# A change to a kernel

A Trainium2 kernel in raw Bass. Each change is traced through the code before it is run; then its result is given, and at the end why.

## The inputs

From the reference program:

~~~python
D_MODEL = 1024
BATCH = 1
SEQ = 1024
DEPTH = 1
DEC_BATCH = 8
DEC_SEQ = 8
PAST_LEN = 1024
PAGE_SIZE = 128
HEAD_DIM = 64
NSA_HEADS = 8
NSA_KV_HEADS = 2
NSA_GROUP = NSA_HEADS // NSA_KV_HEADS
NSA_W = NSA_HEADS * HEAD_DIM
NSA_KV_W = NSA_KV_HEADS * HEAD_DIM
CMP_LEN = 32
CMP_STRIDE = 16
CMP_HID = 128
SLC_BLOCK = 64
SLC_TOPK = 16
WINDOW = 512
RET_HEADS = 4
RET_W = RET_HEADS * HEAD_DIM
RET_CHUNK = 64
MEM_HEADS = 4
MEM_W = MEM_HEADS * HEAD_DIM
N_MEM = 256
MIX_W = NSA_W + RET_W + MEM_W
IN_SIZES = (NSA_W, 2 * NSA_KV_W, 2 * NSA_KV_W, 2 * NSA_KV_W, 3 * NSA_HEADS, NSA_W, RET_W, RET_W, RET_W, RET_W, MEM_W, MEM_W)
IN_W = 2 * NSA_W + 6 * NSA_KV_W + 3 * NSA_HEADS + 4 * RET_W + 2 * MEM_W
Q_BLOCK = 128
ROPE_BASE = 10000.0
EPS = 1e-6
NEG_INF = -1e30
SCALE = HEAD_DIM ** -0.5
kernel_name = 'hymba_nsa_retention_decoder_step'
_drawn_inputs = setup_inputs
def setup_inputs(seed: int = 0) -> dict:
    key = jax.random.key(seed)
    ks = jax.random.split(key, 24)
    f32 = jnp.float32
    nrm = lambda k, s, sc: jax.random.normal(k, s, f32) * sc
    n_pages = PAST_LEN // PAGE_SIZE
    n_used = DEC_BATCH * n_pages
    n_pool = n_used + n_used // 4
    wb = min(WINDOW, PAST_LEN)
    page_table = jax.random.permutation(ks[8], n_pool)[:n_used].reshape(DEC_BATCH, n_pages).astype(jnp.int32)
    return {
        'x_prompt': nrm(ks[0], (BATCH, SEQ, D_MODEL), 1.0),
        'mem_prompt': nrm(ks[1], (BATCH, N_MEM, D_MODEL), 1.0),
        'x_sample': nrm(ks[2], (DEC_BATCH, DEC_SEQ, D_MODEL), 1.0),
        'cache_nsa_cmp': nrm(ks[3], (DEPTH, n_pool, PAGE_SIZE, 2, NSA_KV_HEADS, HEAD_DIM), 1.0),
        'cache_nsa_slc': nrm(ks[4], (DEPTH, n_pool, PAGE_SIZE, 2, NSA_KV_HEADS, HEAD_DIM), 1.0),
        'cache_nsa_win': nrm(ks[5], (DEPTH, DEC_BATCH, wb, 2, NSA_KV_HEADS, HEAD_DIM), 1.0),
        'state_ret': nrm(ks[6], (DEPTH, DEC_BATCH, RET_HEADS, HEAD_DIM, HEAD_DIM), 1.0),
        'cache_mem': nrm(ks[7], (DEPTH, DEC_BATCH, N_MEM, 2, MEM_HEADS, HEAD_DIM), 1.0),
        'page_table': page_table,
        'ln_mix': 1.0 + nrm(ks[9], (DEPTH, D_MODEL), 0.05),
        'w_in': nrm(ks[10], (DEPTH, D_MODEL, IN_W), D_MODEL ** -0.5),
        'cmp_pe': nrm(ks[11], (DEPTH, 2, CMP_LEN, HEAD_DIM), 0.1),
        'cmp_w1': nrm(ks[12], (DEPTH, 2, CMP_LEN * HEAD_DIM, CMP_HID), (CMP_LEN * HEAD_DIM) ** -0.5),
        'cmp_b1': nrm(ks[13], (DEPTH, 2, CMP_HID), 0.02),
        'cmp_w2': nrm(ks[14], (DEPTH, 2, CMP_HID, HEAD_DIM), CMP_HID ** -0.5),
        'ret_gn': 1.0 + nrm(ks[15], (DEPTH, RET_W), 0.05),
        'ln_mem': 1.0 + nrm(ks[16], (DEPTH, D_MODEL), 0.05),
        'w_mem_kv': nrm(ks[17], (DEPTH, D_MODEL, 2 * MEM_W), D_MODEL ** -0.5),
        'w_out': nrm(ks[18], (DEPTH, MIX_W, D_MODEL), MIX_W ** -0.5),
        'ln_final': 1.0 + nrm(ks[19], (D_MODEL,), 0.05),
    }
def setup_inputs(seed=0):
    import zlib
    import numpy as np
    out = dict(_drawn_inputs(seed))
    spreads = {}
    factors = {'cache_nsa_cmp': 2.764,
     'cache_nsa_slc': 4.878,
     'cmp_pe': 5.637,
     'cmp_b1': 8.0,
     'ret_gn': 4.299,
     'cache_mem': 3.24}
    for name, (base, spread) in spreads.items():
        noise = np.random.default_rng([zlib.crc32(name.encode()), seed]).standard_normal(out[name].shape)
        drawn = base * np.exp(spread * noise) if base else spread * noise
        out[name] = jnp.asarray(drawn.astype(out[name].dtype))
    for name, factor in factors.items():
        out[name] = (out[name] * factor).astype(out[name].dtype)
    return out
~~~

## The kernel

This version passes the check below. Parts that the changes do not touch are left out, as marked.

~~~python
import numpy as np
import concourse.bass as bass
from concourse import mybir
F32 = mybir.dt.float32
F32R = mybir.dt.float32r
BF16 = mybir.dt.bfloat16
I32 = mybir.dt.int32
ALU = mybir.AluOpType
ACT = mybir.ActivationFunctionType
AX = mybir.AxisListType
D = 1024
T = 1024
NDB, DS = 8, 8
NS_TOK = NDB * DS
PAST, PAGE, NPOOL = 1024, 128, 80
NPG = PAST // PAGE
HD = 64
QT = T // 128
NT = QT + 1
NM = 256
WIN = 512
# ... lines 22 to 25 left out
NEG = -1e30
# ... lines 27 to 35 left out
def constants():
    f = np.float32
    c = {}
    c["c_ident"] = np.eye(128, dtype=f)
# ... lines 40 to 48 stand in the diff
    for p in range(4):
# ... lines 50 to 56 stand in the diff
    n = np.concatenate([np.arange(T) % 128, np.tile(np.arange(DS), NDB)]) + 1
    ang = pos.astype(f)[:, None] * inv[None, :]
    cs, sn = np.cos(ang).astype(np.float64), np.sin(ang).astype(np.float64)
    dq = SCALE * np.exp(LOG_G[None, :] * n[:, None])
    dk = np.exp(-LOG_G[None, :] * n[:, None])
    dd = np.concatenate([dq, dk], axis=1)
# ... lines 63 to 70 left out
    selb = [(r // 8 == v) for v in range(8)]
    c["c_col"] = np.stack(dec + selkv + selh + selb + [rs], axis=1).astype(f)
    c["c_sum"] = ((r[:, None] // 32 == r[None, :] // 32) & (rs[:, None] == rs[None, :])).astype(f)
# ... lines 74 to 81 stand in the diff
    def __call__(self, name, shape, dt=F32):
        size = int(np.prod(shape[1:])) * (2 if dt == BF16 else 4)
        t = self.nc.alloc_sbuf_tensor_at(self.tag + name, shape, dt, offset=self.at)
        self.at += (size + 31) // 32 * 32
        return t
class Link:
    def __init__(self, eng, sem):
        self.eng, self.sem, self.n = eng, sem, 0
    def do(self, ins):
        self.n += 1
        ins.then_inc(self.sem, 1)
    def wait(self):
        self.eng.wait_ge(self.sem, self.n)
    def step(self, ins):
        self.do(ins)
        self.wait()
def build(nc, io):
    BASE = (nc.sbuf_base + 63) // 64 * 64
    LIMIT = nc.sbuf_usable_end
    sem = {}
    def S(name):
        if name not in sem:
            sem[name] = nc.alloc_semaphore(name)
        return sem[name]
    hD = nc.dram_tensor("h_scratch", [T + NS_TOK, INW], F32, kind="Internal").ap()
# ... lines 107 to 116 left out
    w_n = [n for _, _, n in CHUNKS]
    new_mem = io["new_mem"][0, 0].rearrange("m a h d -> m (a h d)")
    fix = Region(nc, BASE, "f_")
    NCOL = T + NS_TOK + 2 * 128
    xhi = fix("xhi", [128, KT, NCOL + NS_TOK], F32R)
# ... lines 122 to 131 stand in the diff
    oc_end = fix.at
    small = fix("small", [128, 160])
    rowi = [fix(f"rowi{i}", [128, NDB // 2], I32) for i in range(2)]
    rowf = fix("rowf", [128, NDB // 2])
    arena = fix.at
    WMAX = 280
    HST = 4
# ... lines 139 to 149 left out
    psum = nc.alloc_psum_tensor("psum", [128, 8 * 512], F32)
# ... lines 151 to 197 left out
    NNB = 6
# ... lines 199 to 201 left out
    rp = Region(nc, arena, "p_")
    split_at = rp.at
    QA = [rp(f"QA{i}", [128, 12, 128], F32R) for i in range(2)]
    qb1_at = rp.at
    rp.at += 12 * 128 * 4
# ... lines 207 to 214 stand in the diff
    gt = [rp(f"gt{i}", [128, 24]) for i in range(2)]
    pt_at = rp.at
    PTs = [rp(f"PT{i}", [128, 512]) for i in range(NPT0)]
    assert rp.at >= z_at, (rp.at, z_at)
    qd1_at = rp.at
    qd1 = rp("qd1", [128, 12, 128])
    mraw = nc.alloc_sbuf_tensor_at("pk_mraw", [128, M_W], F32, offset=qd1_at)
# ... lines 222 to 228 stand in the diff
    v_at = rp.at
    V = rp("V", [128, 2, QT, 128])
    KM = rp("KM", [128, 4, NM], F32R)
    VM = rp("VM", [128, 2, 256])
    rk = Region(nc, rp.at, "pk_")
# ... lines 234 to 239 left out
    ru = Region(nc, BASE, "s_")
# ... lines 241 to 245 left out
    ru.at = wg_at + 4 * 2 * 512 * 4
# ... lines 247 to 250 left out
    KTw = ru("KTw", [128, 2, WIN])
    KTn = ru("KTn", [128, 2, NS_TOK])
    QP = ru("QP", [128, NDB, 64])
    QM = ru("QM", [128, 2, NDB, 32])
    PC = ru("PC", [128, 64])
    pw_at = ru.at
    PW = ru("PW", [128, WIN + 64])
    PM = nc.alloc_sbuf_tensor_at("s_PM", [128, NM], F32, offset=pw_at)
    ps_at = ru.at
    PSl = ru("PSl", [128, PAST + 64])
# ... lines 261 to 272 left out
    OSp = [ru(f"OSp{i}", [128, 3, HD]) for i in range(2)]
    pp = ru("pp", [128, 64])
    sc = ru("sc", [128, 2, 14])
    sel = ru("sel", [128, 16])
    smx, snb, ssm, rs3 = ru("smx", [128, 10]), ru("snb", [128, 8]), ru("ssm", [128, 10]), ru("rs3", [128, 3])
# ... lines 278 to 283 stand in the diff
    rd = Region(nc, BASE, "d_")
    dwraw = [rd(f"wraw{i}", [128, 4, 512]) for i in range(2)]
    dwhi = [rd(f"whi{i}", [128, KT, 512], F32R) for i in range(2)]
# ... lines 287 to 301 left out
    BLOCKS = [(pair[j], g) for pair in PAIRS for j, g in ((0, 0), (0, 1), (1, 0), (1, 1), (0, 2), (1, 2), (1, 3), (1, 4), (0, 3), (0, 4))]
    UNITS = [(i, l) for i, g in BLOCKS for l in (range(4 * g, 4 * g + 4) if g < 4 else (16, 17))]
# ... lines 304 to 309 left out
    TILES = [6, 1, 0, 7, 5, 2, 3, 4]
    par = {i: k % 2 for k, i in enumerate(TILES)}
# ... lines 312 to 326 left out
    MEM_CHUNKS = (6, 14)
# ... lines 328 to 444 left out
        at = (KT if CHUNKS[e[1]][0] else 0) + k
        return gcol[:, at:at + 1]
    def split_hi(act, e, halves):
        for half in halves:
# ... lines 449 to 454 left out
            raw, hi, _ = split_views(e, half)
# ... lines 456 to 460 left out
    def split_lo(dve, e, halves):
        for half in halves:
# ... lines 463 to 465 left out
            if e[0] == "w":
                for k in range(4):
                    dve.wait_ge(S("w_hi"), before + k + 1)
                    ins = nc.vector.scalar_tensor_tensor(out=lo[:, k], in0=raw[:, k], scalar=split_gain(e, 4 * half + k), in1=hi[:, k].bitcast(F32), op0=ALU.mult, op1=ALU.subtract)
# ... lines 470 to 486 left out
        ch, cl = tile_col(t) + (NS_TOK if t > QT else 0), tile_col(t) - (NS_TOK if t > QT else 0)
# ... lines 488 to 497 left out
        at = tile_col(n) + (NS_TOK if n > QT and dst is xhi or n == QT and dst is xlo else -NS_TOK if n > QT else 0)
        return (xhi if n == QT else dst)[:, 4 * g:4 * g + 4, at:at + tile_rows(n)]
    def sp_trunk(sp):
# ... lines 501 to 511 left out
        for what, n in b_steps:
# ... lines 513 to 534 left out
            elif what == "load_r":
                load_r(sp, n)
                if n == 2:
                    sp.wait_ge(S("r_zero"), 2)
                    for i in range(4):
                        pr, par = i // 2, i % 2
# ... lines 541 to 547 left out
            elif what == "r_s_out":
                sp.wait_ge(S("r_ns"), 4)
                for i in range(4):
                    pr, par = i // 2, i % 2
# ... lines 552 to 581 left out
    def pool_trunk(pool):
        ch = Link(pool, S("r_pool"))
# ... lines 584 to 595 left out
        for what, n in b_steps:
# ... lines 597 to 612 left out
            elif what == "ev":
# ... lines 614 to 622 left out
                dst = new_mem[128 * (t - NT):128 * (t - NT) + 128, c:c + w] if j in MEM_CHUNKS else hD[128 * t:128 * t + r, c:c + w]
# ... lines 624 to 674 left out
    def pe_trunk(pe):
# ... lines 676 to 719 left out
        def second(idx):
# ... lines 721 to 727 left out
            nb = 2 if u < NDB // 2 else 1
# ... lines 729 to 819 left out
    def act_trunk(act):
        act.dma_start(ident[:], io["c_ident"]).then_inc(S("ident_in"), 16)
# ... lines 822 to 830 left out
        for what, n in b_steps:
            if what == "ss":
# ... lines 833 to 836 left out
                nc.scalar.activation(xsq[0:r, :], xraw[n % NX][0:r, :], ACT.Square, accum_out=small[0:r, n:n + 1]).then_inc(S("x_ss"), 1)
# ... lines 838 to 843 left out
            elif what == "rrow":
                act.wait_ge(S("c_kv"), kv_count(NIDX - 1))
                for g in range(2):
                    act.wait_ge(S("rrow_tr"), g + 1)
                    nc.scalar.activation(rrow[:, 512 * g:512 * g + 512], bank(4 + g), ACT.Copy, scale=SCALE).then_inc(S("rrow"), 1)
            elif what in ("split_a", "split_b"):
                split_hi(act, n, (int(what == "split_b"),))
            elif what == "table":
                act.wait_ge(S("r_done"), 2 * NT)
                nc.scalar.activation(small[:, 152:153], ident[:, 0:1], ACT.Exp).then_inc(S("p_table"), 1)
            elif what == "ev" and by_act(proj_jobs[n][0]):
                j, t = proj_jobs[n]
                src, dst = job_out(n), hst[n % HST][0:tile_rows(t)]
# ... lines 857 to 864 left out
                if j == NCH - 1:
                    nc.scalar.activation(dst[:, 0:256], src, ACT.Copy, scale=rstd(t)).then_inc(S("h_evac_act"), 1)
                elif j == 5:
                    nc.scalar.activation(dst[:, 0:256], src[:, 0:256], ACT.Copy, scale=rstd(t)).then_inc(S("h_part"), 1)
                    nc.scalar.activation(dst[:, 256:280], src[:, 256:280], ACT.Sigmoid, scale=rstd(t)).then_inc(S("h_evac_act"), 1)
                else:
                    nc.scalar.activation(dst[:, 0:256], src, ACT.Silu, scale=rstd(t)).then_inc(S("h_evac_act"), 1)
            elif what == "tr":
                if n >= 2:
                    act.wait_ge(S("c_mm"), n - 1)
                if n < 8:
# ... lines 876 to 878 left out
                    dst, src = pe_views(n, cthi)
                    nc.scalar.copy(dst, src).then_inc(S("c_peh"), 1)
                act.wait_ge(S("c_tr"), n + 1)
                dst, src = ct_views(n, cthi)
                nc.scalar.copy(dst, src).then_inc(S("c_hi"), 1)
            elif what == "gelu":
# ... lines 885 to 892 left out
                nc.scalar.activation(hid[n % 2][:, 0:m, 0:63], bank(6, 64 * m).rearrange("p (g c) -> p g c", c=64)[:, :, 0:63],
                                     ACT.Gelu_apprx_tanh, bias=small[:, 64 + v:65 + v]).then_inc(S("c_gelu"), 1)
            elif what == "sec" and n == NIDX - 2:
                act.wait_ge(S("c_l2"), n + 1)
                for kv in range(2):
                    rows = slice(64 * kv, 64 * kv + 64)
                    nc.scalar.copy(KCp[rows, kv, :], psum[rows, 512 * 7:512 * 7 + 64]).then_inc(S("c_kcp_hi"), 1)
# ... lines 900 to 910 left out
            elif what == "qtr":
                act.wait_ge(S("p_q0"), 32)
                act.wait_ge(S("w_split"), 2 * len(ring))
                nc.scalar.copy(QA[0][:, 4 * n:4 * n + 4, :], qd[0][:, 4 * n:4 * n + 4, :]).then_inc(S("q0_hi"), 1)
            elif what == "ktr":
                act.wait_ge(S("p_ktr"), n + 1)
                for kv in range(2):
                    hv, _, src = k_views(n, kv)
                    nc.scalar.copy(hv, src).then_inc(S("p_khi"), 1)
    def dve_trunk(dve):
        ch = Link(dve, S("x_dve"))
# ... lines 922 to 926 left out
        def keep(idx):
# ... lines 928 to 936 left out
            else:
                dve.wait_ge(S("c_kcp_hi"), 2)
                nc.vector.tensor_tensor(KCp[64:128, 0, :], psum[0:64, 512 * 7:512 * 7 + 64], KCp[0:64, 0, :].bitcast(F32), ALU.subtract).then_inc(S("c_kv"), 1)
# ... lines 940 to 942 left out
        for what, n in b_steps:
            if what == "ss":
                r = tile_rows(n)
                dve.wait_ge(S("x_ss"), n + 1)
                nc.vector.tensor_scalar(small[0:r, 16 + n:17 + n], small[0:r, n:n + 1], 1.0 / D, EPS, ALU.mult, ALU.add).then_inc(S("x_ms"), 1)
# ... lines 948 to 954 stand in the diff
                ch.step(nc.vector.reciprocal(small[0:r, 48 + n:49 + n], small[0:r, 32 + n:33 + n]))
                rsqrt_polish(dve, ch, small[0:r, 48 + n:49 + n], small[0:r, 16 + n:17 + n], small[0:r, 64 + n:65 + n])
# ... lines 957 to 961 left out
            elif what == "ev" and proj_jobs[n][1] == QT:
# ... lines 963 to 966 left out
                dst, at = hst[n % HST][0:NS_TOK, 0:w_n[j]], 512 * (n % 4)
                ch.step(nc.vector.tensor_copy(dst, psum[NS_TOK:2 * NS_TOK, at:at + w_n[j]]))
                if by_act(j):
                    nc.vector.tensor_tensor(dst, dst, job_out(n), ALU.add).then_inc(S("h_fold"), 1)
                else:
                    ch.step(nc.vector.tensor_tensor(dst, dst, job_out(n), ALU.add))
                    nc.vector.tensor_scalar(dst, dst, rstd(QT), None, ALU.mult).then_inc(S("h_evac_dve"), 1)
            elif what == "ev" and not by_act(proj_jobs[n][0]):
# ... lines 975 to 978 left out
                dst = hst[n % HST][0:tile_rows(t), 0:w_n[j]]
                if turned(j, t):
                    _, tok = turned_parts(j, t)
                    dve.wait_ge(S("rrow"), 2)
                    nc.vector.tensor_tensor(dst, job_out(n), rrow[:, tok:tok + 256], ALU.mult).then_inc(S("h_evac_dve"), 1)
                else:
                    nc.vector.tensor_scalar(dst, job_out(n), rstd(t), None, ALU.mult).then_inc(S("h_evac_dve"), 1)
            elif what == "tr":
                dve.wait_ge(S("c_hi"), n + 1)
                if n < 8:
                    dst, src = pe_views(n, ctlo)
                    hv, _ = pe_views(n, cthi)
                    nc.vector.tensor_tensor(dst, src, hv.bitcast(F32), ALU.subtract).then_inc(S("c_pel"), 1)
                dst, src = ct_views(n, ctlo)
                hv, _ = ct_views(n, cthi)
                nc.vector.tensor_tensor(dst, src, hv.bitcast(F32), ALU.subtract).then_inc(S("c_lo"), 1)
# ... lines 995 to 997 left out
            elif what == "gelu":
                u, v = item(n)
                if u == 0:
                    dve.wait_ge(S("c_mm"), 4 * n + 4)
                    nc.vector.tensor_tensor(small[:, 64 + v:65 + v], psum[:, 512 * 6 + 256:512 * 6 + 257], b1[:, v:v + 1], ALU.add).then_inc(S("c_bias"), 1)
# ... lines 1003 to 1021 left out
            elif what == "qlo":
                dve.wait_ge(S("q0_hi"), n + 1)
                dve.wait_ge(S("h_mm"), last_job[NCH - 2] + 1)
# ... lines 1025 to 1031 stand in the diff
        pe.wait_ge(S("r_rope"), n + 1)
        if n == 0:
            pe.wait_ge(S("c_kv"), kv_count(NIDX - 1))
# ... lines 1035 to 1088 left out
    class retention_dve:
# ... lines 1090 to 1150 left out
        def finish(self):
            dve, ch = self.dve, self.ch
            v, sd, rs = small[:, 80:116], small[:, 116:152], small[:, 116:152]
            nc.vector.tensor_scalar(v, v, 1.0 / HD, EPS, ALU.mult, ALU.add).then_inc(S("r_ve"), 1)
# ... lines 1155 to 1157 left out
            for n in range(NT):
# ... lines 1159 to 1161 left out
                nc.vector.tensor_tensor(oc, oc, rs[0:r, 4 * n:4 * n + 4].rearrange("p (h o) -> p h o", o=1).to_broadcast([r, 4, HD]), ALU.mult).then_inc(S("r_done"), 1)
    def rsqrt_polish(dve, ch, y, v, tmp, done=None):
# ... lines 1164 to 1179 left out
    def softmaxes(v):
        i, l = UNITS[v]
        base, at = 1024 * ((v + 1) % 2), sm_before[v]
        if l >= 16:
            m = l - 16
            return [(at + j, 24 + 2 * m + j, 3, 2 * m + j, 0, NM, [(base + 512 * j, NM)], 256 * j) for j in range(2)]
        g, j = l // 4, l % 2
        h, k0 = g + 4 * j, 0 if l % 4 < 2 else max(0, i - WIN // 128)
        n = 128 * (i + 1 - k0)
        halves = [(base, n)] if n <= 512 else [(base, n // 2), (base + 512, n // 2)]
        if l % 4 < 2:
            return [(at, 6 * g + j, 0, h, 0, n, halves, 0)]
        if k0 == 0:
            halves = [(base + NC, n)] if n + NC <= 512 else [(base + NC, n // 2), (base + 512 + NC, n // 2)]
            c_at = base
        else:
            c_at = base + 512 + (n // 2 if i == QT - 1 else 448)
        return [(at, 6 * g + 2 + j, 1, h, k0, n, halves, 0), (at + 1, 6 * g + 4 + j, 2, h, 0, 64, [(c_at, NC)], 640)]
# ... lines 1198 to 1213 left out
        for _, _, b, h, _, _, views, _ in softmaxes(v):
# ... lines 1215 to 1237 left out
    def schedule():
        chunks, steps, waiting, outs = [], [], [], []
        act_of, turn, ranks = [], [0], {}
        def add(c):
            kind = c[0]
            copied = kind in ("p", "mk", "mt", "kt", "st")
            act_of.append(turn[0] % 2 == 0 if copied else kind == "sw")
            turn[0] += copied
            chunks.append(c)
            steps.append(("t", len(chunks) - 1))
# ... lines 1248 to 1259 left out
        def pv():
# ... lines 1261 to 1263 left out
            a, k, _ = chunks[pair[1]][2][-1]
# ... lines 1265 to 1344 left out
    def wait_chunk_read(eng, c):
        if chunk_act(c):
            eng.wait_ge(S("pt_act"), chunks_before(c + 1, chunk_act))
        else:
            eng.wait_ge(S("pt_dve"), c + 1 - chunks_before(c + 1, chunk_act))
# ... lines 1350 to 1367 left out
    def s_view(s):
        at, n = s[6][0]
# ... lines 1370 to 1375 stand in the diff
        return c + 1 - chunks_before(c + 1, chunk_act)
    def wait_norm(eng, n):
        eng.wait_ge(S("pt_dve"), chunks_final_dve(place["o", n]))
    def mix_done(t):
        return (S("s_mxo"), 16) if t == QT else (S(f"p_mxo{par[t]}"), 16 * (rank[t] + 1))
# ... lines 1381 to 1384 left out
    def y_out(n, jj):
        t = D_ORDER[n]
        dst = io["y_prompt"][0, 128 * t:128 * t + 128, :] if t < QT else io["y_sample"].rearrange("b s d -> (b s) d")
        return dst if jj is None else dst[:, 512 * jj:512 * jj + 512]
    def sp_attend(sp):
# ... lines 1390 to 1393 left out
            for b in range(4 * g, 4 * g + 4):
                sp.dma_start(MKs[g][:, b % 4], io["cache_mem"][0, b].rearrange("(t p) a h d -> p t (a h d)", p=128)).then_inc(S(f"m_in{g}"), 16)
# ... lines 1396 to 1402 stand in the diff
                page = sp.value_load(pt[0:1, 2 * NPG * p + j:2 * NPG * p + j + 1], min_val=0, max_val=NPOOL - 1)
                sp.dma_start(SG[:, j // NPG, j % NPG, :], io["cache_nsa_slc"][0, bass.ds(page, 1)].rearrange("o t a k d -> (o t) (a k d)")).then_inc(S("s_in"), 16)
        for kv in range(2):
            sp.dma_start(qs[:, :, kv, :], srows[:, 256 * kv:256 * kv + 256].rearrange("p (g d) -> p g d", g=4)).then_inc(S("s_const"), 16)
        sp.dma_start(qms[:], srows[:, C_QM:C_QM + 256]).then_inc(S("s_const"), 16)
# ... lines 1408 to 1413 stand in the diff
        sp.dma_start(VM[:], new_mem[:, 256:512].rearrange("(t p) n -> p t n", p=128)).then_inc(S("p_k2"), 16)
        for o, c, w in ((0, C_ZN, 512), (512, C_ZR, 256), (768, C_ZM, 256)):
# ... lines 1416 to 1462 left out
    def s_prob(k, w):
        if k < 8:
            return PSl[:, 128 * k:128 * k + w]
        if k < 12:
            return PW[:, 128 * (k - 8):128 * (k - 8) + w]
# ... lines 1468 to 1474 stand in the diff
        pe.wait_ge(S("vc_zero"), 1)
        pe.wait_ge(S("p_kw"), 2)
        def qk(v):
            i, l = UNITS[v]
# ... lines 1479 to 1483 left out
                pe.wait_ge(S("p_qs"), 3 * q_rank[i] + 2)
            elif l == 16 and i != FIRST:
# ... lines 1486 to 1512 stand in the diff
            return l
        def transposes(c):
# ... lines 1515 to 1518 left out
            if kind[0] == "p":
                _, v, tiles = kind
# ... lines 1521 to 1527 left out
            elif kind[0] == "o":
                n = kind[1]
                pe.wait_ge(S("p_ot"), n + 1)
                for j in range((numbers(BLOCKS[n][1]).stop - numbers(BLOCKS[n][1]).start) // 2):
                    l = nc.tensor.transpose(o[:, 128 * j:128 * j + 128], OT[:, 128 * j:128 * j + 128], ident[:])
            elif kind[0] == "x":
                _, d, part = kind
                r = tile_rows(D_ORDER[d])
                pe.wait_ge(S(f"d_m{d % 2}"), 16 * (d // 2 + 1))
# ... lines 1537 to 1543 stand in the diff
                    nc.tensor.transpose(o[:, 256 + 64 * br:320 + 64 * br], kvn[0:NS_TOK, 256 * br:256 * br + 128], ident[0:64, 0:64])
                for pr in range(2):
                    l = nc.tensor.transpose(o[:, 384 + 64 * pr:448 + 64 * pr], qms[:, 128 * pr:128 * pr + 128], ident[0:64, 0:64])
# ... lines 1547 to 1570 left out
            elif kind[0] == "kt":
                _, p, k = kind
# ... lines 1573 to 1576 left out
                for j in range(4):
                    src = SG[:, k // 2, 4 * (k % 2) + j, 0:128] if k < 4 else WG[:, k - 4, j, 0:128]
                    l = nc.tensor.transpose(o[:, 128 * j:128 * j + 128], src, ident[:])
            elif kind[0] == "sc":
                p = kind[1]
# ... lines 1582 to 1598 stand in the diff
                l = pair_scores(o, p, lambda par: KTs[:, par, 512 * a:512 * a + 512])
            elif kind[0] == "st":
                _, p, part = kind
                pe.wait_ge(S("s_exp"), 3 * p + (2 if part == 2 else 3))
                for j, (k, w) in enumerate(S_CHUNKS[part]):
# ... lines 1604 to 1624 left out
        def pv(pair):
# ... lines 1626 to 1636 left out
            for m in range(len(sides[0])):
                for j in range(2):
# ... lines 1639 to 1641 left out
                    _, num, b, h, k0, keys = softmaxes(vj)[a][0:6]
# ... lines 1643 to 1651 left out
        def project(d):
            pe.wait_ge(S("pt_dve"), chunks_final_dve(x_last[d]))
# ... lines 1654 to 1692 left out
    def sample_copy(eng, copy, c, sem):
# ... lines 1694 to 1699 left out
        elif kind[0] == "kt":
            k = kind[2]
            copy(KTs[:, k // 2, 512 * (k % 2):512 * (k % 2) + 512] if k < 4 else KTw[:, k - 4, :], src).then_inc(sem, 1)
        elif kind[0] == "sw":
            copy(PW[:, 0:WIN], src).then_inc(sem, 1)
# ... lines 1705 to 1708 left out
    def split_dst(c, lo):
        _, i, part = p_chunks[c]
# ... lines 1711 to 1724 left out
    def act_attend(act):
        act.wait_ge(S("h_mm"), len(proj_jobs))
        def sample_exp(p, j):
            act.wait_ge(S("s_nb"), 3 * p + j + 1)
            dst = (PC[:, 0:63], PW[:], PSl[:])[j]
            nc.scalar.activation(dst, dst, ACT.Exp, bias=snb[:, 4 + j:5 + j], scale=SCALE, accum_out=ssm[:, 4 + j:5 + j]).then_inc(S("s_exp"), 1)
        for what, n in p_steps:
            if what == "sm":
# ... lines 1733 to 1739 left out
                act.wait_ge(S("p_nb"), sm_count(v))
                for s in softmaxes(v):
                    g = s[0]
# ... lines 1743 to 1749 stand in the diff
                if kind[0] == "x":
                    act.wait_ge(S("p_tr"), n + 1)
                    if kind[1] < 2:
# ... lines 1753 to 1767 left out
            elif what == "copy_win":
                act.dma_start(io["new_win_s"][0, :, 0:WIN - DS].rearrange("b t a k d -> b (t a k d)").rearrange("b (c e) -> b c e", c=16),
                              io["cache_nsa_win"][0, :, DS:WIN].rearrange("b t a k d -> b (t a k d)").rearrange("b (c e) -> b c e", c=16)).then_inc(S("out_done"), 16)
# ... lines 1771 to 1774 left out
            elif what == "me":
                act.wait_ge(S("m_nb"), n + 1)
                nc.scalar.activation(PM[:], PM[:], ACT.Exp, bias=snb[:, n:n + 1], scale=SCALE, accum_out=ssm[:, n:n + 1]).then_inc(S("m_exp"), 1)
# ... lines 1778 to 1787 left out
            elif what == "y":
                r = tile_rows(D_ORDER[n])
                for jj in range(2):
# ... lines 1791 to 1793 left out
                    nc.scalar.activation(y_half(yo, n, jj), y_half(yt, n, jj), ACT.Square, accum_out=small[0:r, n + 80 * jj:n + 80 * jj + 1]).then_inc(S("d_ss"), 1)
                act.wait_ge(S("d_ms"), n + 1)
                nc.scalar.activation(small[0:r, 32 + n:33 + n], small[0:r, 16 + n:17 + n], ACT.Sqrt).then_inc(S("d_sd"), 1)
                if n == NT - 1:
                    act.wait_ge(S("d_y"), 2 * n + 1)
                    act.wait_ge(S("y_rs"), 1)
                    nc.scalar.activation(y_half(yo, n, 0), y_half(yo, n, 0), ACT.Copy, scale=small[0:r, 48 + n:49 + n]).then_inc(S("y_fin"), 1)
                    act.wait_ge(S("y_fin"), 1)
                    act.dma_start(y_out(n, 0), y_half(yo, n, 0)).then_inc(S("y_last"), 16)
# ... lines 1803 to 1816 stand in the diff
            dve.wait_ge(S("p_exp"), sm_count(last_of_block[n]))
            if n >= 2:
                wait_norm(dve, n - 2)
            ch.step(nc.vector.reciprocal(w, ssum[:, par[i], us]))
            dve.wait_ge(S("p_gw"), gate_rank[i] + 1)
            nc.vector.scalar_tensor_tensor(out=w, in0=w, scalar=1e30, in1=gw[:, par[i], us], op0=ALU.min, op1=ALU.mult).then_inc(S("p_rw"), 1)
        def normalize(c):
# ... lines 1824 to 1831 left out
            nc.vector.tensor_tensor(Oi[n % 2][:, 0:n_g, :], bank(4 + c % 3, n_g * HD).rearrange("p (u d) -> p u d", d=HD),
                                    w.rearrange("p (u o) -> p u o", o=1).to_broadcast([128, n_g, HD]), ALU.mult).then_inc(S("pt_dve"), 1)
# ... lines 1834 to 1837 left out
        def sample_chunk(c):
            kind, o = p_chunks[c], bank(4 + c % 3)
            dve.wait_ge(S("p_tr"), c + 1)
            if kind[0] == "sq":
                nc.vector.tensor_copy(qT[:], o).then_inc(S("pt_dve"), 1)
            elif kind[0] == "mq":
                g = kind[1]
                nc.vector.tensor_copy(PM[:], o[:, 0:256]).then_inc(S("pt_dve"), 1)
                wait_chunk_read(dve, c)
                sample_top(g, PM[:], g + 1, "m_nb")
            elif kind[0] == "mv":
# ... lines 1849 to 1853 left out
                for h in range(1, 3):
                    ch.step(nc.vector.scalar_tensor_tensor(out=t, in0=oh[:, h], scalar=colc[:, 6 + h:7 + h], in1=t, op0=ALU.mult, op1=ALU.add))
                nc.vector.scalar_tensor_tensor(out=t, in0=oh[:, 3], scalar=colc[:, 9:10], in1=t, op0=ALU.mult, op1=ALU.add).then_inc(S("pt_dve"), 1)
                wait_chunk_read(dve, c)
                nc.vector.tensor_scalar(t, t, ssm[:, 2 + g:3 + g], None, ALU.mult).then_inc(S("m_o"), 1)
# ... lines 1859 to 1866 stand in the diff
            elif kind[0] == "si":
                p = kind[1]
                nc.vector.tensor_copy(pp[:, 1:64], o[:, 0:63]).then_inc(S("pt_dve"), 1)
                wait_chunk_read(dve, c)
                ch.step(nc.vector.tensor_reduce(out=sc[:, 0], in_=pp[:, 4:60].rearrange("p (n r) -> p n r", r=4), op=ALU.add, axis=AX.X))
                ch.step(nc.vector.tensor_tensor(sc[:, 0], sc[:, 0], pp[:, 8:64].rearrange("p (n r) -> p n r", r=4)[:, :, 0], ALU.add))
            elif kind[0] == "ss":
                a = kind[2]
                nc.vector.tensor_tensor(PSl[:, 512 * a:512 * a + 512].rearrange("p (n c) -> p n c", c=64), o.rearrange("p (n c) -> p n c", c=64),
                                        sel[:, 8 * a:8 * a + 8].rearrange("p (n o) -> p n o", o=1).to_broadcast([128, 8, 64]), ALU.add).then_inc(S("pt_dve"), 1)
            else:
# ... lines 1878 to 1886 left out
                nc.vector.scalar_tensor_tensor(out=t[:], in0=oh[:, :, 1], scalar=colc[:, 5:6], in1=t[:], op0=ALU.mult, op1=ALU.add).then_inc(S("pt_dve"), 1)
                wait_chunk_read(dve, c)
                nc.vector.tensor_tensor(t[:], t[:], rs3[:].rearrange("p (r o) -> p r o", o=1).to_broadcast([128, 3, HD]), ALU.mult).then_inc(S("s_o"), 1)
        for what, n in p_steps:
            if what == "max":
                maxima(n)
            elif what == "t":
                kind = p_chunks[n][0]
                if kind == "x":
                    dve.wait_ge(S("p_shi"), split_rank[n] + 1)
                    nc.vector.tensor_tensor(split_dst(n, True), split_src(n), split_dst(n, False).bitcast(F32), ALU.subtract).then_inc(S("pt_dve"), 1)
# ... lines 1898 to 1901 left out
                        pt_copy(dve, nc.vector.tensor_copy, n, S("pt_dve"))
                    elif kind in ("mk", "mt", "kt", "st"):
                        sample_copy(dve, nc.vector.tensor_copy, n, S("pt_dve"))
# ... lines 1905 to 1914 left out
            elif what == "s2":
                ch.step(nc.vector.tensor_reduce(out=smx[:, 8:9], in_=sc[:, 0], op=ALU.min, axis=AX.X))
                ch.step(nc.vector.tensor_scalar(sc[:, 1], sc[:, 0], smx[:, 8:9], None, ALU.is_equal))
            elif what == "s3":
                ch.step(nc.vector.tensor_tensor(sc[:, 1], sc[:, 1], cblk[:], ALU.mult))
                ch.step(nc.vector.tensor_reduce(out=smx[:, 9:10], in_=sc[:, 1], op=ALU.max, axis=AX.X))
# ... lines 1921 to 1926 stand in the diff
                sample_top(6, PSl[:], 3 * n + 3, "s_nb")
            elif what == "w_lo":
# ... lines 1929 to 1933 left out
            elif what == "y":
# ... lines 1935 to 1938 left out
                for jj in range(2):
# ... lines 1940 to 1946 left out
                    nc.vector.tensor_tensor(y_half(yt, n, jj), psum[0:r, o:o + 512], x, ALU.add).then_inc(S("d_sum"), 1)
# ... lines 1948 to 1952 left out
                nc.vector.scalar_tensor_tensor(out=v, in0=small[0:r, 80 + n:81 + n], scalar=1.0 / D, in1=v0, op0=ALU.mult, op1=ALU.add).then_inc(S("d_ms"), 1)
# ... lines 1954 to 1969 left out
    def pool_mix_group(pool, ch, n):
# ... lines 1971 to 1973 left out
        if g == 0:
            pool.wait_ge(S(f"p_z{par[i]}"), 48 * (rank[i] + 1))
# ... lines 1976 to 1984 left out
    def pool_gates(pool, i):
        pool.wait_ge(S(f"p_g{par[i]}"), 16 * (rank[i] + 1))
# ... lines 1987 to 1993 left out
    def pool_attend(pool):
        ch = Link(pool, S("p_pool"))
# ... lines 1996 to 1999 left out
        def load_z(i):
            rows = slice(128 * i, 128 * i + 128)
            if prev[i] is not None:
                pool.wait_ge(S(f"p_mxo{par[i]}"), 16 * rank[i])
            pool.dma_start(gt[par[i]][:], hD[rows, C_G:C_G + 24]).then_inc(S(f"p_g{par[i]}"), 16)
            for o, c, n in ((0, C_ZN, 512), (512, C_ZR, 256), (768, C_ZM, 256)):
                pool.dma_start(zt[par[i]][:, o:o + n], hD[rows, c:c + n]).then_inc(S(f"p_z{par[i]}"), 16)
# ... lines 2007 to 2022 left out
        for what, n in p_steps:
            if what == "q":
                i, part = n
                split = 3 * q_rank[i] + part + 1
                pool.wait_ge(S(f"p_q{par[i]}"), 32 * (rank[i] + 1))
# ... lines 2028 to 2031 left out
                pool.tensor_copy(QA[par[i]][:, to, :], raw).then_inc(S("p_qh"), 1)
                pool.wait_ge(S("p_qh"), 3 * q_rank[i] + part + 1)
                pool.tensor_tensor(QB[par[i]][:, to, :], raw, QA[par[i]][:, to, :].bitcast(F32), ALU.subtract).then_inc(S("p_qs"), 1)
            elif what == "t" and p_chunks[n][0] == "sq":
# ... lines 2036 to 2049 left out
                pool.tensor_copy(KTn[:], qT[:, 256:384].rearrange("p (r c) -> p r c", r=2)).then_inc(S("s_q"), 1)
# ... lines 2051 to 2072 left out
    with nc.Block() as block:
        @block.sync
        def _(sp):
# ... lines 2076 to 2080 left out
        def _(pe):
            pe_attend(pe, pe_trunk(pe))
        @block.scalar
        def _(act):
# ... lines 2085 to 2087 left out
        def _(dve):
# ... lines 2089 to 2091 left out
        def _(pool):
# ... lines 2093 to 2100 left out
def kernel(**inputs):
# ... lines 2102 to 2104 left out
    arrays, io = {}, {}
    for name, a in {**inputs, **constants()}.items():
        a = np.ascontiguousarray(a)
        arrays[f"in_{name}"] = a
        io[name] = nc.dram_tensor(f"in_{name}", a.shape, mybir.dt.from_np(a.dtype), kind="ExternalInput").ap()
    for name, shape in _OUTS:
        io[name] = nc.dram_tensor(f"out_{name}", shape, F32, kind="ExternalOutput").ap()
# ... lines 2112 to 2114 left out
~~~

## The check

Each version is built for the chip and then run in the instruction-level simulator with its race detector on. The run must end, and the outputs must be finite and agree with the reference within bounds. A version can fail by a data race, a semaphore race, a deadlock, NaN or inf, wrong values, a read of memory that it has not written, or a refusal by the build. The simulator fills memory that was never written with NaN and refuses most reads of bytes that still belong to an earlier tile. The race detector takes semaphore waits and drains, with what follows from them, as order. Queue order serves between TensorE's matmuls and transposes, except in the row-tile case below; on another engine it does not order a compute instruction's write after an earlier compute instruction's read, whatever the distance. It also counts as data races, when nothing orders them, two engines on one PSUM bank and 32-partition quadrant, reads included; two matmuls from different row tiles of one tiling mode into one bank and quadrant; and two Pool instructions in which different Q7 cores both read or both write the same 16 partitions, the cores being counted from each operand's start partition. A wait on an engine's compute instruction covers its earlier compute instructions. Most reads of SBUF or PSUM bytes last written under another tensor's name are refused, padding included.

## Change 1, to the kernel above

~~~diff
--- before.py
+++ after.py
@@ -40,9 +40,9 @@
     q, k = np.arange(128)[:, None], np.arange(128)[None, :]
     causal = np.where(k > q, NEG, 0.0)
     tail = np.where(k <= q, NEG, 0.0)
-    cmpm = [np.where((16 * np.arange(64)[None, :] + 31 <= 128 * i + q) & (np.arange(64)[None, :] < 63), 0.0, NEG) for i in range(QT)]
-    for m in cmpm:
-        m[:, 63] = NEG / 10
+    cmp0 = np.where(16 * np.arange(64)[None, :] + 31 <= q, 0.0, NEG)
+    cmp0[:, 63] = NEG / 10
+    cmpm = np.where(16 * (np.arange(112)[None, :] - 56) + 31 <= q, 0.0, NEG)
     r = np.arange(128)
     rb, rs = r // 64, r % 8
     new = []
@@ -50,7 +50,8 @@
         j = np.arange(64)
         new.append(np.where((j[None, :] // 8 == 2 * p + rb[:, None]) & (j[None, :] % 8 <= rs[:, None]), 0.0, NEG))
     winh = np.where(np.arange(8)[None, :] <= rs[:, None], NEG, 0.0)
-    c["c_mask"] = np.concatenate([causal, tail] + cmpm + new + [winh], axis=1).astype(f)
+    c["c_mask"] = np.concatenate([tail, causal, cmp0, cmpm], axis=1).astype(f)
+    c["c_new"] = np.concatenate(new + [winh], axis=1).astype(f)
     half = HD // 2
     inv = (10000.0 ** (-np.arange(half) / half)).astype(f)
     pos = np.concatenate([np.arange(T), np.tile(PAST + np.arange(DS), NDB)])
@@ -74,8 +75,8 @@
     blk = np.tile(np.arange(14, dtype=f)[None, :] + 1, (128, 1))
     c["c_blk"] = blk
     return c
-M_CAUSAL, M_TAIL, M_CMP, M_NEW, M_WINH = 0, 128, 256, 256 + 64 * QT, 256 + 64 * QT + 256
-M_W = M_WINH + 8
+M_W = 128 + 128 + 64 + 112
+NEAR_W = 128 + 896 + 128
 class Region:
     def __init__(self, nc, at, tag):
         self.nc, self.at, self.tag = nc, at, tag
@@ -122,10 +123,11 @@
     xlo = fix("xlo", [128, KT, NCOL - NS_TOK], F32R)
     ident_at = fix.at
     ident = fix("ident", [128, 128])
-    identb = fix("identb", [128, 128], BF16)
+    cmpb = fix("cmpb", [128, 112], BF16)
     colc = fix("colc", [128, 19])
     KCs = fix("KCs", [128, NDB, 64])
     VC = fix("VC", [128, NDB + 1, 128])
+    kcp_at = fix.at
     KCp = fix("KCp", [128, 2, 64], F32R)
     oc_at = fix.at
     OC = fix("OC", [128, NT, 256])
@@ -207,8 +209,10 @@
     QB = [rp("QB0", [128, 12, 128], F32R), nc.alloc_sbuf_tensor_at("p_QB1", [128, 12, 128], F32R, offset=qb1_at)]
     assert rp.at <= split_at + 2 * (4 * 4 * WMAX) + 2 * (KT * 4 * WMAX) and qb1_at + 12 * 128 * 4 >= split_at + 2 * (4 * 4 * WMAX) + KT * 4 * WMAX
     P = [rp(f"P{i}", [128, T]) for i in range(2)]
-    ssum = rp("ssum", [128, 2, 28])
-    gw = rp("gw", [128, 2, 28])
+    rs = Region(nc, kcp_at, "p_")
+    ssum = rs("ssum", [128, 2, 28])
+    gw = rs("gw", [128, 2, 28])
+    assert rs.at <= kcp_at + 512
     nb = rp("nb", [128, NNB])
     rw = rp("rw", [128, 2, 8])
     zt = [rp(f"zt{i}", [128, D]) for i in range(2)]
@@ -222,7 +226,10 @@
     assert 4 * M_W <= rp.at - qd1_at
     qd0_at = rp.at
     qd = [rp("qd0", [128, 12, 128]), qd1]
-    maskb = rp("maskb", [128, M_W], BF16)
+    near_at = rp.at
+    near = nc.alloc_sbuf_tensor_at("p_near", [128, 2 * (NEAR_W - 320)], BF16, offset=near_at)
+    rp.at += 2 * NEAR_W
+    cmpb0 = rp("cmpb0", [128, 64], BF16)
     ks_at = rp.at
     KS = rp("KS", [128, 2, T], F32R)
     KW = rp("KW", [128, 2, NC + T + NC], F32R)
@@ -278,6 +285,7 @@
     zs = ru("zs", [NS_TOK, D])
     pt = ru("pt", [1, NDB * NPG], I32)
     gs = ru("gs", [NS_TOK, 24])
+    cnew = ru("cnew", [128, 4 * 64 + 8])
     on_s = ru("on_s", [NS_TOK, 8, 3, HD])
     om_s = ru("om_s", [NS_TOK, 4, HD])
     assert ru.at <= ident_at, (ru.at, ident_at)
@@ -948,7 +956,6 @@
                 if n == 1:
                     dve.wait_ge(S("const_in"), 16)
                     dve.wait_ge(S("ident_in"), 16)
-                    nc.vector.tensor_copy(identb[:], ident[:]).then_inc(S("identb"), 1)
             elif what == "rs":
                 r = tile_rows(n)
                 dve.wait_ge(S("x_sd"), n + 1)
@@ -1025,7 +1032,11 @@
                 nc.vector.tensor_tensor(QB[0][:, 4 * n:4 * n + 4, :], qd[0][:, 4 * n:4 * n + 4, :], QA[0][:, 4 * n:4 * n + 4, :].bitcast(F32), ALU.subtract).then_inc(S("q0_lo"), 1)
             elif what == "maskb":
                 dve.wait_ge(S("p_m"), 16)
-                nc.vector.tensor_copy(maskb[:], mraw[:]).then_inc(S("p_maskb"), 1)
+                nc.vector.memset(near[:, 128:1024], 0.0)
+                nc.vector.tensor_copy(near[:, 0:128], mraw[:, 0:128])
+                nc.vector.tensor_copy(near[:, 1024:1152], mraw[:, 128:256])
+                nc.vector.tensor_copy(cmpb0[:], mraw[:, 256:320])
+                nc.vector.tensor_copy(cmpb[:], mraw[:, 320:432]).then_inc(S("p_maskb"), 1)
     KV_BANKS = (5, 6, 4, 5)
     def r_transposes(pe, n):
         r = tile_rows(n)
@@ -1370,6 +1381,14 @@
         if len(s[6]) == 1:
             return psum[:, at:at + n]
         return psum[:, at:at + 1024].rearrange("p (a b) -> p a b", a=2)[:, :, 0:n]
+    def mask_view(v, s):
+        i, n = UNITS[v][0], s[5]
+        if s[2] == 2:
+            return cmpb[:, 56 - 8 * i:120 - 8 * i] if i else cmpb0[:]
+        if s[2] == 1 and s[4] > 0 or s[2] == 1 and i == WIN // 128:
+            return near[:].rearrange("p (a b) -> p a b", a=2)[:, :, 0:n // 2]
+        m = near[:, NEAR_W - n:NEAR_W]
+        return m if len(s[6]) == 1 else m.rearrange("p (a b) -> p a b", a=2)
     def sm_count(v):
         return softmaxes(v)[-1][0] + 1
     def chunks_final_dve(c):
@@ -1396,7 +1415,7 @@
         def load_pair(p):
             sp.wait_ge(S("p_tr"), (place["sv", p - 1] if p else place["mv", 1]) + 1)
             if p == 0:
-                sp.wait_ge(S("s_const"), 112)
+                sp.wait_ge(S("s_const"), 128)
             for b in range(2):
                 sp.dma_start(WG[:, b], io["cache_nsa_win"][0, 2 * p + b].rearrange("(t p) a k d -> p t (a k d)", p=128)).then_inc(S("s_win"), 16)
             for j in range(2 * NPG):
@@ -1408,6 +1427,7 @@
         sp.dma_start(kvn[0:NS_TOK], srows[:, C_KVS:C_KVS + 512]).then_inc(S("s_const"), 16)
         sp.dma_start(csum[:], io["c_sum"]).then_inc(S("s_const"), 16)
         sp.dma_start(cblk[:], io["c_blk"]).then_inc(S("s_const"), 16)
+        sp.dma_start(cnew[:], io["c_new"]).then_inc(S("s_const"), 16)
         sp.dma_start(pt[:], io["page_table"].rearrange("b p -> (b p)").rearrange("(a n) -> a n", a=1)).then_inc(S("s_const"), 16)
         load_mem(0)
         load_mem(1)
@@ -1468,7 +1488,6 @@
         return {T_NEWS: PSl[:, 1024:1088], T_NEWW: PW[:, 512:576], T_CMP: PC[:, 0:64]}[k]
     def pe_attend(pe, finish):
         pe.wait_ge(S("p_klo"), 10)
-        pe.wait_ge(S("p_maskb"), 1)
         wait_evac(pe, max(q for q, (j, _) in enumerate(proj_jobs) if not by_act(j)))
         last = len(proj_jobs) - 1
         assert last % 4 == 0 and all(by_act(j) for j, _ in proj_jobs[last - 3:])
@@ -1486,27 +1505,11 @@
                 pe.wait_ge(S("p_qs"), 3 * q_rank[i] + 3)
             if v >= 2:
                 pe.wait_ge(S("p_exp"), sm_count(v - 2))
-            masked = set()
-            for _, _, b, h, k0, n, views, _ in softmaxes(v):
-                for a, (at, w) in enumerate(views):
-                    if b == 2:
-                        om, m_at = psum[:, at:at + w], M_CMP + 64 * i
-                    elif b == 1 and i >= WIN // 128 and a == 0:
-                        om, m_at = psum[:, at:at + 128], M_TAIL
-                    elif b < 2 and a == len(views) - 1:
-                        om, m_at = psum[:, at + w - 128:at + w], M_CAUSAL
-                    else:
-                        continue
-                    fresh = at // 512 not in masked
-                    masked.add(at // 512)
-                    nc.tensor.matmul(om, identb[:], maskb[:, m_at:m_at + om.shape[1]], start=fresh, stop=False, skip_group_check=True)
             for at, w, k, hq in score_parts(v):
                 o = psum[:, at:at + w]
-                nc.tensor.matmul(o, QA[par[i]][:, hq, :], k, start=at // 512 not in masked, stop=False, skip_group_check=True)
+                nc.tensor.matmul(o, QA[par[i]][:, hq, :], k, start=True, stop=False, skip_group_check=True)
                 l = nc.tensor.matmul(o, QB[par[i]][:, hq, :], k, start=False, stop=True, skip_group_check=True)
             l.then_inc(S("p_qk"), 1)
-        def mask_add(out, m_at):
-            return nc.tensor.matmul(out, identb[:], maskb[:, m_at:m_at + out.shape[1]], start=False, stop=True, skip_group_check=True)
         def pair_scores(out, p, keys):
             for par in range(2):
                 l = nc.tensor.matmul(out[64 * par:64 * par + 64], QP[:, 2 * p + par, :], keys(par), start=True, stop=True, skip_group_check=True)
@@ -1537,7 +1540,7 @@
                 for j in range(4):
                     l = nc.tensor.transpose(o[:, 128 * j:128 * j + r], mt[d % 2][0:r, 512 * part + 128 * j:512 * part + 128 * j + 128], ident[0:r, 0:r])
             elif kind[0] == "sq":
-                pe.wait_ge(S("s_const"), 112)
+                pe.wait_ge(S("s_const"), 128)
                 for g in range(4):
                     nc.tensor.transpose(o[:, 64 * g:64 * g + 64], qs[:, g], ident[0:64, 0:64])
                 for br in range(2):
@@ -1582,17 +1585,14 @@
                 pe.wait_ge(S("s_q"), 7)
                 pair_scores(o[:, 0:63], p, lambda par: KCs[:, 2 * p + par, 0:63])
                 pair_scores(o[:, 64:128], p, lambda par: KTn[:, 0, :])
-                mask_add(o[:, 64:128], M_NEW + 64 * p)
-                pair_scores(o[:, 128:192], p, lambda par: KTn[:, 1, :])
-                l = mask_add(o[:, 128:192], M_NEW + 64 * p)
+                l = pair_scores(o[:, 128:192], p, lambda par: KTn[:, 1, :])
             elif kind[0] == "si":
                 pe.wait_ge(S("s_pcn"), kind[1] + 1)
                 l = nc.tensor.matmul(o[:, 0:63], csum[:], PC[:, 0:63], start=True, stop=True)
             elif kind[0] == "sw":
                 p = kind[1]
                 wait_chunks_read(pe, [place["kt", p, 4], place["kt", p, 5]])
-                pair_scores(o, p, lambda par: KTw[:, par, :])
-                l = mask_add(o[:, 0:8], M_WINH)
+                l = pair_scores(o, p, lambda par: KTw[:, par, :])
             elif kind[0] == "ss":
                 _, p, a = kind
                 wait_chunks_read(pe, [place["kt", p, a], place["kt", p, a + 2]])
@@ -1743,7 +1743,7 @@
                     dst = P[v % 2][:, s[7]:s[7] + s[5]]
                     if len(s[6]) == 2:
                         dst = dst.rearrange("p (a b) -> p a b", a=2)
-                    nc.scalar.activation(dst, s_view(s), ACT.Exp, bias=nb[:, g % NNB:g % NNB + 1],
+                    nc.scalar.activation(dst, s_view(s), ACT.Exp, bias=nb[:, g % NNB:g % NNB + 1], scale=1.0 if s[2] == 3 else -1.0,
                                          accum_out=ssum[:, par[i], s[1]:s[1] + 1]).then_inc(S("p_exp"), 1)
             elif what == "t":
                 kind = p_chunks[n]
@@ -1803,14 +1803,18 @@
     def dve_attend(dve):
         ch = Link(dve, S("p_dve"))
         dve.wait_ge(S("h_mm"), len(proj_jobs))
+        dve.wait_ge(S("p_maskb"), 1)
         def maxima(v):
             dve.wait_ge(S("p_qk"), v + 1)
             for s in softmaxes(v):
                 g = s[0]
                 if g >= NNB:
                     dve.wait_ge(S("p_exp"), g - NNB + 1)
-                nc.vector.tensor_reduce(out=nb[:, g % NNB:g % NNB + 1], in_=s_view(s), op=ALU.max, axis=AX.X if len(s[6]) == 1 else AX.XY,
-                                        negate=True).then_inc(S("p_nb"), 1)
+                if s[2] == 3:
+                    nc.vector.tensor_reduce(out=nb[:, g % NNB:g % NNB + 1], in_=s_view(s), op=ALU.max, axis=AX.X, negate=True).then_inc(S("p_nb"), 1)
+                else:
+                    nc.vector.tensor_tensor_reduce(out=s_view(s), in0=s_view(s), in1=mask_view(v, s), scale=-1.0, scalar=-NEG / 10, op0=ALU.add, op1=ALU.min,
+                                                   accum_out=nb[:, g % NNB:g % NNB + 1]).then_inc(S("p_nb"), 1)
         def weights(n):
             i, us = BLOCKS[n][0], numbers(BLOCKS[n][1])
             w = rw[:, n % 2, 0:us.stop - us.start]
@@ -1859,8 +1863,9 @@
             elif kind[0] == "sc":
                 p = kind[1]
                 ch.do(nc.vector.tensor_copy(PC[:, 0:63], o[:, 0:63]))
-                ch.do(nc.vector.tensor_copy(PSl[:, PAST:PAST + 64], o[:, 64:128]))
-                nc.vector.tensor_copy(PW[:, WIN:WIN + 64], o[:, 128:192]).then_inc(S("pt_dve"), 1)
+                m = cnew[:, 64 * p:64 * p + 64]
+                ch.do(nc.vector.tensor_tensor(PSl[:, PAST:PAST + 64], o[:, 64:128], m, ALU.add))
+                nc.vector.tensor_tensor(PW[:, WIN:WIN + 64], o[:, 128:192], m, ALU.add).then_inc(S("pt_dve"), 1)
                 ch.wait()
                 wait_chunk_read(dve, c)
                 sample_top(4, PC[:, 0:63], 3 * p + 1, "s_nb")
@@ -1921,6 +1926,7 @@
                 ch.step(nc.vector.tensor_scalar(sel[:, 1:15], cblk[:], smx[:, 9:10], NEG, ALU.is_equal, ALU.mult))
             elif what == "mw":
                 wait_chunk_read(dve, place["sw", n])
+                ch.step(nc.vector.tensor_tensor(PW[:, 0:8], PW[:, 0:8], cnew[:, 256:264], ALU.add))
                 sample_top(5, PW[:], 3 * n + 2, "s_nb")
             elif what == "ms":
                 wait_chunk_read(dve, place["ss", n, 1])
~~~

### Trace

1. Hunks in order.
- Constants: `c_mask` becomes tail, causal, `cmp0` (64), `cmpm` (112), 432 columns; `c_new` holds 264 columns.
- `M_W` = 432, `NEAR_W` = 1152.
- `identb` (256 B) is replaced by `cmpb` (224 B); `kcp_at` marks `KCp`.
- `ssum`, `gw` move onto `KCp`'s bytes.
- `maskb` is replaced by `near` (declared 1664 bf16 columns, region advanced 2304 B) and `cmpb0`.
- `cnew` is added to `ru`.
- The `identb` copy is removed.
- Step "maskb": one memset and four copies on VectorE.
- `mask_view` is new.
- `s_const` waits go 112 to 128; one more DMA, into `cnew`.
- TensorE loses its `p_maskb` wait, the mask matmuls and `mask_add`; every QA score matmul has `start=True`.
- Exp gets `scale=-1.0` for branches 0 to 2.
- `maxima` uses `tensor_tensor_reduce` in place on PSUM.
- "sc" and "mw" add `cnew` on VectorE.

2. Sizes and layout. `near` spans 2 × 832 × 2 = 3328 B from `near_at`, while `rp.at += 2 * NEAR_W` advances 2304 B. So `cmpb0` lies at bytes 2304 to 2431 of `near` (columns 1152 to 1215), and `KS` starts at byte 2432 (column 1216). Does anything touch the overlap through `near`? The writes cover 0:128, 128:1024 and 1024:1152, all below 1152. The reads follow in step 3. The fixed region shrinks by 32 B; `rp` gives back 448 B for `ssum`/`gw` and takes 2432 B against the old 2 × 1032 = 2064 B, padded to 2080 B: net 96 B smaller. `assert rp.at >= z_at` comes after that 448 B loss and `z_at` is defined in lines left out. `cnew` adds 1056 B under `assert ru.at <= ident_at`; that total cannot be formed.

3. `mask_view` by hand.
- Branch 0, i = 0: n = 128, `near[:, 1024:1152]`, causal only. For i = 7: n = 1024, `near[:, 128:1152]`, halves of 512, zeros then causal at the end.
- Branch 1, i = 3: n = 512, `near[:, 640:1152]`, one view.
- Branch 1, i ≥ 4: n = 640, halves of 320. The rearrange gives b = 832, so the views are columns 0:320 (tail, zeros) and 832:1152 (zeros, causal). Both stay within written columns, so the overlap of step 2 is never read.
- Branch 2, i = 1: `cmpb[:, 48:112]`, column j tests 16(j − 8) + 31 ≤ q, which is 16j + 31 ≤ 128 + q. For i = 7: `cmpb[:, 0:64]`; j = 63 gives 143 ≤ q, false, so NEG; for smaller i it is false as well. For i = 0, `cmpb0` keeps NEG/10 at column 63.
The masks match the old ones.

4. The arithmetic. The reduce writes −(s + m) and accumulates the minimum, seeded at +1e29, so `nb` = −max(s + m). Exp with `scale=-1.0` computes exp((s + m) − max). A fully masked row at i = 0 has −(s + m) = 1e29 at column 63 and 1e30 elsewhere, as before. The instruction takes one PSUM tensor input and one SBUF input, and writes fp32; the Trainium skill, "PSUM — Partial Sum Buffer", allows one PSUM tensor input and 4-byte writes on VectorE. The operands are legal.

5. Ordering of the new PSUM write. It follows `dve.wait_ge(S("p_qk"), v + 1)`; Exp follows `act.wait_ge(S("p_nb"), sm_count(v))`, which counts both softmaxes of a unit. The bank is reused at v + 2 after `pe.wait_ge(S("p_exp"), sm_count(v - 2))`, which chains back through `p_nb`. Closed.

6. `start=True` on every part. Each part is a QA matmul that clears the bank's bits, then a QB matmul on the same columns; parts are not interleaved. Clearing touches bits and not data, so a finished part in the same bank keeps its sums. In "sc" and "sw" nothing accumulates any more.

7. Step "maskb". The five writes are disjoint, only the last increments `p_maskb`, and a wait on it covers the earlier ones. `dve_attend` waits `p_maskb` ≥ 1 before the first read. The removed `pe.wait_ge(S("p_maskb"), 1)` guarded only mask matmuls in the printed lines. The `identb` increment is removed and no wait on `S("identb")` is removed with it; none is printed, so no finding arises there.

8. `s_const`. Printed DMAs: `qs` twice, `qms`, `kvn`, `csum`, `cblk`, `pt` make 7 × 16 = 112, agreeing with the old constant; `cnew` makes 128, and both waits ask for the full count. VectorE reads `cnew` in "sc" after `dve.wait_ge(S("p_tr"), c + 1)`, and TensorE passed `s_const` ≥ 128 at "sq", which precedes "sc" through `s_q` ≥ 7. In "mw" the add follows `wait_chunk_read(dve, place["sw", n])` and `ch.step` orders it before `sample_top`. These reads are ordered.

9. `ssum` and `gw` on `KCp`. `KCp` is 2 × 64 × 4 = 512 B; `ssum` takes bytes 0 to 223, `gw` 224 to 447, so the assert holds. `KCp` is written in the trunk: `nc.scalar.copy(KCp[rows, kv, :], ...)` and the VectorE subtract into `KCp[64:128, 0, :]`. Who reads it, and when? If `score_parts` used `KCp` directly as the key of branch 2, the first `accum_out=ssum[...]` would overwrite keys still needed. Against that: `KW` has shape `[128, 2, NC + T + NC]`, with 64 extra columns at each end; for k0 = 0 the compressed scores sit at `base` directly before the window scores at `base + NC`, and for i = QT − 1 directly after them at `base + 512 + n // 2`. That points to the compressed keys being copied into `KW`. For i = 5, 6 they form a separate part at `base + 960`, whose key operand is in lines left out. The copy and `score_parts` are left out.

10. Order of the new writers against the copy out of `KCp`. TensorE starts attention with `pe.wait_ge(S("p_kw"), 2)`; two increments fit one copy per end of `KW`. `ssum` is written by Exp after `p_nb`, after `p_qk`, after that wait, so the first `ssum` write follows whatever `p_kw` counts. `gw` has a different writer: `pool_gates`, whose printed wait is `pool.wait_ge(S(f"p_g{par[i]}"), 16 * (rank[i] + 1))`, on the gate DMA from `hD` only. The first call for tiles 6 and 1 writes into `gw[:, 0]` and `gw[:, 1]`, within bytes 224 to 447, which are `KCp` bytes of both kv. No printed line orders that write after the trunk's `KCp` accesses or after `p_kw`, and the diff adds no wait to `pool_attend`. If the copy ran on Pool itself, queue order would not order the write after the read. The rest of `pool_gates` and the start of `pool_attend` are left out. Before the change `gw` lay over split buffers with its own ordering; that ordering was not made for `KCp`. The "q" step on Pool has only `p_q` and `p_qh` waits printed.

11. Reads under the new names. `ch.step(nc.vector.reciprocal(w, ssum[:, par[i], us]))` follows `p_exp`, and `gw` is read after `p_gw`; both read columns written under their own names, as before the move.

12. Weighing. Masks, signs, counts and PSUM ordering all close on printed lines, and no fault is certain. The riskiest new access is the write of `ssum` and `gw` over `KCp`. For `ssum` it is closed by `pe.wait_ge(S("p_kw"), 2)` through `p_qk` and `p_nb`. For `gw` the closing line is not printed, but neither is a racing read, so no failure can be followed from the printed code; a data race there is the leading alternative, ahead of a space assert. The forecast is a pass, with moderate confidence.

Verdict before the run: it passes the check (chance of passing: 57 in 100).

### Result

The version produced NaN or inf.

~~~text
NonfiniteError: p_rw_124 has 62 nonfinite elements, 8.072916666666668%
~~~

## Trying a fix

The message finds 62 nonfinite elements in `p_rw`, 8.07 % of 768, which is 128 rows by the 6 units of one `rw` block. In tile 0, `cmp0` masks every real column for rows 0 to 30, and two heads make 62. There column 63 must set the maximum. `cmpb0` is bf16, so `NEG / 10` is rounded: 1e29 is 161.56 / 128 times 2^96 and becomes 162 / 128, about 1.0027e29. The seed `scalar=-NEG / 10` stays fp32 1e29, so it wins `ALU.min`. Exp then sees about -2.7e26, the row sum in `ssum` is 0, and `reciprocal` writes inf. Step 4 took both for one number. The new `tensor_tensor_reduce` line set this off. A repair needs a seed above every wanted minimum; `-NEG` supplies it, and any mask rounding stays harmless. No other printed reduction is seeded.

~~~diff
--- before.py
+++ after.py
@@ -1814,5 +1814,5 @@
                     nc.vector.tensor_reduce(out=nb[:, g % NNB:g % NNB + 1], in_=s_view(s), op=ALU.max, axis=AX.X, negate=True).then_inc(S("p_nb"), 1)
                 else:
-                    nc.vector.tensor_tensor_reduce(out=s_view(s), in0=s_view(s), in1=mask_view(v, s), scale=-1.0, scalar=-NEG / 10, op0=ALU.add, op1=ALU.min,
+                    nc.vector.tensor_tensor_reduce(out=s_view(s), in0=s_view(s), in1=mask_view(v, s), scale=-1.0, scalar=-NEG, op0=ALU.add, op1=ALU.min,
                                                    accum_out=nb[:, g % NNB:g % NNB + 1]).then_inc(S("p_nb"), 1)
         def weights(n):
~~~

With seed 1e30, column 63 gives the minimum in the 31 masked rows, its Exp argument is exactly 0 and the sum is 1. Every other row has an open column far below the seed. No count or space total changes. The remaining risk is a race that the stop hid: the Pool write of `gw` over `KCp`, whose ordering lies in left-out lines. No printed line shows it racing, so a pass is more likely. Chance of passing: 77 in 100.

The patched version passed the check.

The run confirms that the seed was the fault: with `scalar=-NEG` the outputs are finite and within bounds; the patched version was not run on a chip. The patch cures the fault, adds no order and keeps every part of the change. The race over `KCp` that the forecast feared, a guess at left-out lines, was not reported. An unrounded `cmpb0` would be another place to mend: its sentinel would then equal the old seed, and a seed equal to the minimum serves, so the try's "above every wanted minimum" asks for more than is needed.

## Why change 1 failed

The rule comes from the code: a seed for a minimum must not lie below the true minimum of any row, taken after the mask is rounded to its stored dtype. Before the change the `tensor_reduce` had no seed, so column 63 itself set the maximum and its rounding did not matter.

On a chip, the following `scalar=1e30, op0=ALU.min` would likely clamp an inf and multiply zero probabilities (not run).

The trace in hindsight. Step 4 visited the spot and closed it wrongly: "A fully masked row at i = 0 has −(s + m) = 1e29 at column 63 and 1e30 elsewhere, as before." The printed `cmpb0 = rp("cmpb0", [128, 64], BF16)` shows that the mask is rounded, and one rounding by hand puts it above the seed. So "`nb` = −max(s + m)", and with it "exp((s + m) − max)", is false for rows 0 to 30 of tile 0, and "as before" ignored that the old reduce had no seed. Following `ssum` = 0 into step 11's reciprocal would have reached inf.

Step 12's "no fault is certain" falls with it. Its alternative, the `gw` write over `KCp`, stands unchanged in the patched version, where the race detector reported nothing. The sizes and counts of steps 2, 8 and 9 recount correctly.

Step 3 has two slips that did no harm. For branch 1 at i = 3, `n + NC <= 512` fails, so `softmaxes` gives two views of 256 and not "one view"; `mask_view` splits the same columns 640 to 1151 in two. "The masks match the old ones" misses column 63 for i ≥ 1, which was NEG/10 and is now NEG; every row there has an unmasked column, so both give 0.

To carry over. When a row maximum or minimum moves into a seeded reduction, compare the seed with the sentinel of a fully masked row after rounding to the mask's stored dtype, and follow that row's sum into the reciprocal.
